# A change to a kernel

A Trainium2 kernel in raw Bass. Each change is traced through the code before it is run; then its result is given, and at the end why.

## The inputs

From the reference program:

~~~python
D_MODEL = 1024
BATCH = 1
SEQ = 512
DEPTH = 2
GRID_W = 64
NA_HEADS = 8
NA_HEAD_DIM = 64
NA_WIN_ROWS = 8
NA_WIN_COLS = 16
NA_W = NA_HEADS * NA_HEAD_DIM
RET_HEADS = 4
RET_QK_DIM = 128
RET_V_DIM = 256
RET_CHUNK = 128
RET_QK_W = RET_HEADS * RET_QK_DIM
RET_V_W = RET_HEADS * RET_V_DIM
ROPE_BASE = 10000.0
IN_SIZES = (NA_W, NA_W, NA_W, RET_QK_W, RET_QK_W, RET_V_W, RET_V_W, D_MODEL, D_MODEL)
IN_SPLITS = tuple(int(s) for s in np.cumsum(IN_SIZES)[:-1])
D_IN = int(sum(IN_SIZES))
D_FF = 2816
CONV_W = 3
PLE_DIM = 256
LN_EPS = 1e-5
GN_EPS = 1e-6
DEEPNORM_ALPHA = (2.0 * DEPTH) ** 0.25
DEEPNORM_BETA = (8.0 * DEPTH) ** -0.25
DEPTH_2 = 1
D_MIX = D_MODEL
D_POOL = D_MIX // 2
D_SSM = D_MIX - D_POOL
POOL_WINDOWS = (2, 4, 8, 16)
N_POOL_GROUPS = len(POOL_WINDOWS)
POOL_GROUP = D_POOL // N_POOL_GROUPS
SSM_GROUP = 16
N_SSM_GROUPS = D_SSM // SSM_GROUP
SSM_STATE = 64
D_FF_2 = -(-8 * D_MODEL // (3 * 256)) * 256
RMS_EPS = 1e-6
DT_MIN = 1e-3
DT_MAX = 1e-1
def setup_inputs(seed=0):
    out = dict(first_inputs(seed))
    for name, value in second_inputs(seed + 1).items():
        if name != "x":
            out[name + "_2"] = value
    return out
def setup_inputs(seed=0):
    import zlib
    import numpy as np
    out = dict(_drawn_inputs(seed))
    spreads = {}
    factors = {'na_rpb': 48.0,
     'ret_decay_b': 21.408,
     'w_branch_a': 5.518,
     'conv_b': 8.0,
     'norm_mix_2': 6.115,
     'pool_scale_2': 6.814,
     'lam_re_2': 64.0,
     'lam_im_2': 42.6,
     'log_dt_2': 43.52,
     'b_re_2': 60.344,
     'b_im_2': 60.392,
     'c_re_2': 59.288,
     'c_im_2': 59.08,
     'b_glu_2': 200.0,
     'norm_ffn_2': 16.581,
     'norm_final_2': 22.443,
     'ret_decay_f': 23.848,
     'ln1_b': 8.0,
     'ln2_b': 8.0}
    for name, (base, spread) in spreads.items():
        noise = np.random.default_rng([zlib.crc32(name.encode()), seed]).standard_normal(out[name].shape)
        drawn = base * np.exp(spread * noise) if base else spread * noise
        out[name] = __import__('jax').numpy.asarray(drawn.astype(out[name].dtype))
    for name, factor in factors.items():
        out[name] = (out[name] * factor).astype(out[name].dtype)
    return out
~~~

## The kernel

This version passes the check below. Parts that the changes do not touch are left out, as marked.

~~~python
import concourse.bass as bass
from concourse import mybir
from contextlib import ExitStack
F32 = mybir.dt.float32
F32R = mybir.dt.float32r
ALU = mybir.AluOpType
ACT = mybir.ActivationFunctionType
P = 128
T = 512
D = 1024
KT = D // P
DEPTH = 2
GRID_W, ROWS, WIN_ROWS, WIN_COLS = 64, 8, 8, 16
NA_HEADS, NA_DH = 8, 64
CB = GRID_W // 16
HB, HC = GRID_W // 8, 8
# ... lines 17 to 22 stand in the diff
ALPHA = (2.0 * DEPTH) ** 0.25
LN_EPS, GN_EPS, RMS_EPS = 1e-5, 1e-6, 1e-6
RING = 4
UT = 8
FIRST_PIECES = ((0, 2), (2, 4), (4, 8))
FIRST_X = ((0, 1), (1, 2), (2, 3), (3, 4), (4, 6), (6, 8))
ATT_U, BR_U, OUT_U, PLE_U, UP_U, DOWN_U = 4 * 12, 2 * 8, 8, 10, 2 * FT, FT
ATT0 = 0
BR0 = ATT0 + ATT_U
OUT0 = BR0 + BR_U
PLE0 = OUT0 + OUT_U
UP0 = PLE0 + PLE_U
DOWN0 = UP0 + UP_U
LAYER_U = DOWN0 + DOWN_U
ATT_R0 = 0
BR_R0 = ATT_R0 + 48
OUT_R0 = BR_R0 + 20
PLE_R0 = OUT_R0 + 8
UP_R0 = PLE_R0 + 8
DOWN_R0 = UP_R0 + 44
LAYER_R = DOWN_R0 + 8
BR_M0 = 0
PLE_M0 = BR_M0 + 4
DOWN_M0 = PLE_M0 + 6
LAYER_M = DOWN_M0 + 6
MIX = DEPTH
MIN_U0, GLU_U0, MS_U0, MP_U0, GU_U0 = 0, 8, 10, 14, 18
MDOWN_U0 = GU_U0 + UP_U
MIX_U = MDOWN_U0 + DOWN_U
MIN_R0, GLU_R0, MS_R0, MP_R0, GU_R0 = 0, 8, 12, 20, 28
MDOWN_R0 = GU_R0 + UP_U
GLU_M0, MS_M0, MP_M0, MDOWN_M0 = 0, 2, 6, 10
N_UNITS = DEPTH * LAYER_U + MIX_U
STREAM_GLU, STREAM_OUT = 8, 10
WINDOWS = (2, 4, 8, 16)
SP_T = 4
SG, SCH, SN = 32, 16, 64
ST = SG * SN // P
BT = 4
NB = T // BT
LAM = SP_T * SN + ST
NORM_C, POOLS_C, SKIP_C, BGLU_C, HALF_C, QUART_C, INV_C = 0, 24, 28, 32, 36, 38, 42
MPAR = INV_C + SP_T * 16
LEVELS = NB.bit_length() - 1
N_POW = LEVELS + BT.bit_length() - 2
QUARTER = 1.5707963267948966
QUARTER_HI = 1.5703125
QUARTER_MID = 0.00048375129699707031
QUARTER_LO = QUARTER - QUARTER_HI - QUARTER_MID
LN2 = 0.6931471805599453
LN2_HI = 0.693359375
LN2_LO = LN2 - LN2_HI
ROUND = 1.5 * 2.0 ** 23
EXP_MAX, EXP_MIN = 88.0, -87.0
OUT_ORDER, OUT_EARLY = (0, 1, 6, 7, 2, 3, 4, 5), 6
DOWN_ORDER, DOWN_EARLY = (0, 1, 7, 2, 3, 4, 5, 6), 7
LN_ADDS = OUT_EARLY - 1 + DOWN_EARLY - 1
EIG_TILE = 14
EXP_C = [1 / 5040, 1 / 720, 1 / 120, 1 / 24, 1 / 6, 1 / 2, 1.0]
SIN_C = [1 / 362880, -1 / 5040, 1 / 120, -1 / 6]
COS_C = [-1 / 3628800, 1 / 40320, -1 / 720, 1 / 24, -1 / 2]
def build(nc, a, out):
    ctx = ExitStack()
    with ctx:
        at = [nc.sbuf_base]
        def place(name, shape, dt=F32, offset=None):
            size = 4
            for s in shape[1:]:
                size *= s
            if offset is None:
                offset, at[0] = at[0], at[0] + (size + 31) // 32 * 32
            return nc.alloc_sbuf_tensor_at(name, shape, dt, offset=offset)
        def sem(name):
            return ctx.enter_context(nc.semaphore(name))
        at[0] = (at[0] + 31) // 32 * 32
        ring_raw = place("ring_raw", [P, RING, UT, P])
        ring_hi = place("ring_hi", [P, RING, UT, P], F32R)
        ring_lo = place("ring_lo", [P, RING, UT, P], F32R)
        stage, w_hi, w_lo = ([x[:, i, :, :] for i in range(RING)] for x in (ring_raw, ring_hi, ring_lo))
        first_raw, first_hi, first_lo = (x[:, 0:2, :, :] for x in (ring_raw, ring_hi, ring_lo))
        xh = place("xh", [P, KT, T], F32R)
        xl = place("xl", [P, KT, T], F32R)
        z_at = at[0]
        z = place("z", [P, KT, T])
        ident = place("ident", [P, P])
        mean_w = place("mean_w", [P, P])
        pick = place("pick", [P, 4, P])
        ln_eps = place("ln_eps", [P, 1])
        warm = place("warm", [P, 1])
        gn_eps = place("gn_eps", [P, 1])
        lnp = place("lnp", [P, DEPTH, 4, KT])
        convp = place("convp", [P, DEPTH, 4, 2 * FT])
        decay = place("decay", [P, 2, DEPTH * RET_H])
        decay_a = place("decay_a", [P, 2 * DEPTH * RET_H])
        decay_b = place("decay_b", [P, 2 * DEPTH * RET_H])
# ... lines 118 to 124 stand in the diff
        conv_b = [place(f"conv_b{i}", [P, T], offset=c_at + 4096 + 2048 * i) for i in range(2)]
        a_at = at[0]
        gates = place("gates", [P, 16, T])
        merged_p = place("merged_p", [P, 16, T], F32R, offset=a_at)
        yb = place("yb", [P, KT, T])
        yb_lo = place("yb_lo", [P, KT, T], F32R, offset=a_at + 32768)
        ya = place("ya", [P, 4, T])
        ya_lo = place("ya_lo", [P, 4, T], F32R, offset=a_at + 49152)
        tmp_at = at[0]
        yb_hi = place("yb_hi", [P, KT, T], F32R)
        ya_hi = place("ya_hi", [P, 4, T], F32R)
        p_at = at[0]
        p_raw = place("p_raw", [P, PLE_T, T])
        p_hi = place("p_hi", [P, PLE_T, T], F32R, offset=a_at + 32768)
        p_lo = place("p_lo", [P, PLE_T, T], F32R, offset=a_at + 36864)
        s_t = place("s_t", [P, 8, KEYS], offset=z_at)
        pr_hi = place("pr_hi", [P, 4, CHUNK], F32R, offset=z_at)
        st_lo = place("st_lo", [P, 2, RET_DV], F32R, offset=z_at + 4096)
        pr_lo = place("pr_lo", [P, 4, CHUNK], F32R, offset=z_at + 8192)
        sg = place("sg", [P, 2, T], offset=z_at + 12288)
        bias = place("bias", [P, 2, KEYS], offset=z_at + 8192)
        bias_raw = place("bias_raw", [P, 2, 3 * P], offset=z_at + 12288)
        masks_raw = [place(f"masks_raw{i}", [P, 3, 3 * P], offset=o) for i, o in enumerate((a_at + 24576, z_at - KT * T * 4))]
        na_q, na_k = (place(f"na_{n}", [P, T], F32R, offset=tmp_at + 2048 * i) for i, n in enumerate("qk"))
        r_v_lo = place("r_v_lo", [P, 4, RET_DV], F32R, offset=tmp_at)
        na_v = place("na_v", [P, CB, P], offset=tmp_at + 4096)
        r_q, r_k = (place(f"r_{n}", [P, T], offset=tmp_at + 6144 + 2048 * i) for i, n in enumerate("qk"))
        r_lo = [place(f"r_{n}_lo", [P, T], F32R, offset=tmp_at + 6144 + 4096 * i) for i, n in enumerate("qk")]
        kd_hi = place("kd_hi", [P, 4, RET_DK], F32R, offset=tmp_at + 4096)
        kd_lo = place("kd_lo", [P, 4, RET_DK], F32R, offset=tmp_at + 8192)
        st_hi = place("st_hi", [P, 2, RET_DV], F32R, offset=tmp_at + 20480)
        r_tmp = place("r_tmp", [P, T], offset=tmp_at + 10240)
        na_lo = [place(f"na_{n}_lo", [P, T], F32R, offset=tmp_at + 12288 + 2048 * i) for i, n in enumerate("qk")]
        r_v = place("r_v", [P, 4, RET_DV], F32R, offset=tmp_at + 12288)
        r_hi = [place(f"r_{n}_hi", [P, T], F32R, offset=tmp_at + 16384 + 2048 * i) for i, n in enumerate("qk")]
# ... lines 160 to 170 stand in the diff
        rstd = place("rstd", [P, T], offset=a_at + 16384)
        p_sig = [place(f"p_sig{i}", [P, T], offset=a_at + 18432 + 2048 * i) for i in range(4)]
        g_hi = place("g_hi", [P, FT, T], F32R, offset=a_at)
        g_lo = place("g_lo", [P, FT, T], F32R, offset=a_at + FT * T * 4)
        at[0] = max(at[0], a_at + 2 * FT * T * 4)
        z_sum_at = at[0]
        z_sum = place("z_sum", [P, T])
        rms_sb = place("rms_sb", [P, T], offset=z_sum_at)
        abar_at = at[0]
        abar = place("abar", [P, 2, SP_T, SN])
        t_s1 = place("t_s1", [P, 4, NB], offset=abar_at)
        st = place("st", [P, 10, ST])
        powers = place("powers", [P, N_POW, 2, ST])
        mpar = place("mpar", [P, MPAR])
        rms_eps = place("rms_eps", [P, 1])
        dt = place("dt", [P, 4, SP_T + ST])
        assert at[0] <= nc.sbuf_usable_end, (at[0], nc.sbuf_usable_end)
        eig_at = a_at + FT * T * 4 + EIG_TILE * T * 4
        eig = [place(f"eig{i}", [P, LAM], offset=eig_at + LAM * 4 * i) for i in range(8)]
        lam = place("lam", [P, 2, LAM], offset=eig_at + LAM * 32)
        int_at = eig_at + LAM * 40
        eig_tmp = place("eig_tmp", [P, LAM], offset=eig_at + LAM * 48)
        dt_tmp = place("dt_tmp", [P, SP_T + ST], offset=a_at + 16384)
        assert LAM * 52 <= (FT - EIG_TILE) * T * 4
        exp2 = place("exp2", [P, LAM], mybir.dt.int32, offset=int_at)
        exp2_dt = place("exp2_dt", [P, SP_T + ST], mybir.dt.int32, offset=a_at + 16384 + 128)
        xh_at = z_at - 2 * KT * T * 4
        c_pow = place("c_pow", [P, ST, 2, BT + 1, 2 * SCH], offset=xh_at)
        ph_c = place("ph_c", [P, ST, NB], offset=xh_at + 20480)
        t_c = [place(f"t_c{i}", [P, ST, 2 * SCH], offset=xh_at + 28672 + 2048 * i) for i in range(2)]
        ph_tc = place("ph_tc", [P, ST, NB // 2], offset=xh_at + 28672)
        b_st = place("b_st", [P, 2, ST, 2 * SCH], offset=xh_at + 28672)
        ph_s = place("ph_s", [P, ST, NB], offset=c_at)
        c_st = place("c_st", [P, 2, ST, 2 * SCH], offset=c_at + 8192)
        ph_ts = place("ph_ts", [P, ST, NB // 2], offset=c_at + 8192)
        run = [place(f"run{i}", [P, T], offset=c_at + 8192 + 2048 * i) for i in range(2)]
        scan_tab = [place(f"scan_tab{i}", [P, 4, NB], offset=c_at + 8192 + 2048 * i) for i in range(2)]
        w_b = place("w_b", [P, BT, 2, SP_T, SN], offset=a_at)
        glu_sig = [place(f"glu_sig{i}", [P, T], offset=a_at + 2048 * i) for i in range(2)]
        rstd_2 = place("rstd_2", [P, T], offset=a_at + 4096)
        w_b2 = place("w_b2", [P, BT, 2, SP_T, 2, SN], offset=a_at + 8192)
        yg_hi = place("yg_hi", [P, SP_T, T], F32R, offset=a_at + 8192)
        yg_lo = place("yg_lo", [P, SP_T, T], F32R, offset=a_at + 16384)
        rstd_1 = place("rstd_1", [P, P], offset=a_at + 24576)
        t_s0 = place("t_s0", [P, 4, NB], offset=a_at + 24576)
        w_pool = place("w_pool", [P, SP_T, P], offset=a_at + 26624)
        t_b = [place(f"t_b{i}", [P, SP_T, SN], offset=a_at + 28672 + 1024 * i) for i in range(2)]
        xm_hi = place("xm_hi", [P, KT, T], F32R, offset=a_at + 32768)
        xm_lo = place("xm_lo", [P, KT, T], F32R, offset=a_at + 49152)
        mix_hi = place("mix_hi", [P, KT, T], F32R, offset=a_at + 32768)
        mix_lo = place("mix_lo", [P, KT, T], F32R, offset=a_at + 49152)
        u_all = place("u_all", [P, KT, T], offset=a_at + 65536)
        sq_1 = [place(f"sq_1{i}", [P, T], offset=a_at + 65536 + 2048 * i) for i in range(KT)]
        sq_2 = [place(f"sq_2{i}", [P, T], offset=a_at + 65536 + 2048 * i) for i in range(4)]
        k_conv = place("k_conv", [P, SP_T, BT, P], offset=a_at + 81920)
        states = [place(f"states{q}", [P, 2, 4, NB], offset=o)
                  for q, o in enumerate((a_at, a_at + 4096, a_at + 28672, xh_at + 28672))]
        sq_3 = [place(f"sq_3{i}", [P, T], offset=c_at + 2048 * i) for i in range(4)]
        out_t = place("out_t", [P, KT, T], offset=xh_at)
        rstd_3 = place("rstd_3", [P, T], offset=xh_at + KT * T * 4)
        silu = [place(f"silu{i}", [P, T], offset=c_at + 2048 * i) for i in range(2)]
        scaled = [place(f"scaled{i}", [P, T], offset=c_at + 8192 + 2048 * i) for i in range(2)]
        hidden = [place(f"hidden{i}", [P, T], offset=c_at + 4096 + 2048 * i) for i in range(2)]
# ... lines 234 to 240 left out
        assert at[0] <= nc.sbuf_usable_end, (at[0], nc.sbuf_usable_end)
# ... lines 242 to 263 left out
        delta_in, masks_in, cos_sin_in = sem("delta_in"), sem("masks_in"), sem("cos_sin_in")
# ... lines 265 to 314 left out
        scan_zero, scan_rates = sem("scan_table_starts"), sem("scan_table_rates")
        u_placed = sem("ssm_input_by_place")
        state_re, state_im = sem("ssm_state_re"), sem("ssm_state_im")
        y_done, y_skip, y_gelu = sem("ssm_y_done"), sem("ssm_y_skip"), sem("ssm_y_gelu")
        yg_hi_s, yg_lo_s, y_ssm = sem("yg_hi"), sem("yg_lo"), sem("y_ssm")
        mix_hi_s, mix_lo_s = sem("mix_hi"), sem("mix_lo")
        silu_done, hidden_done = sem("silu_done"), sem("hidden_done")
        gu_hi, gu_lo = sem("hidden_hi"), sem("hidden_lo")
        dve_passed = sem("dve_passed")
        block = ctx.enter_context(nc.Block())
        def stand(eng, passed):
            eng.sem_inc(passed, 1)
        lam_steps = [0]
        def block_view(ap):
            return ap.rearrange("p (r b c) -> p b r c", r=ROWS, b=CB)
        def key_view(ap):
            return ap.rearrange("p (r b c) -> p b r c", r=ROWS, b=HB)
        def in_key_order(copy, dst, src, done):
            for n, (block, half) in enumerate(((0, 1), (1, 0), (1, 1), (2, 0))):
                part = src[:, :, block * P:(block + 1) * P].rearrange("p m (r h c) -> p m r h c", r=ROWS, h=2)[:, :, :, half, :]
                copy(dst[:, :, 64 * n:64 * n + 64].rearrange("p m (r c) -> p m r c", r=ROWS), part).then_inc(done, 1)
        def key_cols(j):
            return slice(64 if j == 0 else 0, 192 if j == CB - 1 else KEYS)
        def first_key(j):
            return min(max(128 * j - 64, 0), T - KEYS)
        def score_cols(j):
            cols, ahead = key_cols(j), first_key(j) - (128 * j - 64)
            return slice(cols.start - ahead, cols.stop - ahead)
        def score_tile(j, hh):
            return (S_BANK if j < 2 else T_BANK)[hh][:, j % 2 * KEYS:(j % 2 + 1) * KEYS]
        def key_chunks(j):
            return (slice(0, P), j), (slice(P, KEYS), (j + 1) % CB)
        def mask_of(j):
            return 0 if j == 0 else 2 if j == CB - 1 else 1
        def free_before(L, r, i=0):
            return L * (LAYER_R // 2) + i + r // 2 + 1
        def after_result(L, r, i=0):
            return bank_free[r % 2], free_before(L, r, i) + 1
        @block.sync
        def _(sp):
            def load(s, u):
                src = a["w"][u] if isinstance(u, int) else a["w"][bass.ds(u, 1)].rearrange("s p n -> p (s n)")
                sp.dma_start(stage[s][:, :, :].rearrange("p t n -> p (t n)"), src).then_inc(landed[s], 16)
            def load_x(i):
                first, end = FIRST_X[i]
                sp.dma_start(z[:, first:end, :], a["x"][:, first:end, :]).then_inc(x_in[i], 16)
            for i in range(len(FIRST_X)):
                load_x(i)
            load(2, 2)
            load(3, 3)
            sp.dma_start(masks_raw[0][:, :, :], a["masks"]).then_inc(masks_in, 16)
# ... lines 366 to 372 stand in the diff
                sp.dma_start(dst[:], a[src]).then_inc(params_in, 16)
            def load_halves(s, u, half):
                src = a["w"][u:u + 2][:, :, half * 4 * P:(half + 1) * 4 * P].rearrange("s p n -> p s n")
                sp.dma_start(stage[s][:, :, :].rearrange("p (s k) n -> p s (k n)", s=2), src).then_inc(landed[s], 16)
            mix_u = DEPTH * LAYER_U
            with sp.Fori(1, (mix_u + GLU_U0) // RING) as n:
                for s in range(RING):
                    sp.wait_ge(lo_done, n * RING + (s - RING + 1))
                    load(s, n * RING + s)
            for u in range(GLU_U0, GU_U0 + 2):
                s = u % RING
                sp.wait_ge(lo_done, mix_u + u - RING + 1)
                if u < MS_U0:
                    load(s, mix_u + STREAM_GLU + u - GLU_U0)
                elif u < MP_U0:
                    load_halves(s, mix_u + STREAM_OUT + 2 * (u - MS_U0), 1)
                elif u < GU_U0:
                    load_halves(s, mix_u + STREAM_OUT + 2 * (u - MP_U0), 0)
                else:
                    load(s, mix_u + u)
            with sp.Fori((mix_u + GU_U0 + 2) // RING, N_UNITS // RING) as n:
                for s in range(RING):
                    sp.wait_ge(lo_done, n * RING + (s - RING + 1))
                    load(s, n * RING + s)
            for first, end in ((0, 2), (2, 4), (4, 6), (6, 7), (7, 8)):
                sp.wait_ge(normed, MIX * 2 * KT + end)
                sp.dma_start(out[:, first:end, :], out_t[:, first:end, :]).then_inc(out_done, 16)
            sp.wait_ge(out_done, 16 * 5)
        @block.gpsimd
        def _(pool):
            def low_part(n, s):
                pool.wait_ge(hi_done, n * RING + (s + 1))
                pool.tensor_tensor(w_lo[s][:, :, :], stage[s][:, :, :], w_hi[s][:, :, :].bitcast(F32),
                                   ALU.subtract).then_inc(lo_done, 1)
            tt, ts = pool.tensor_tensor, pool.tensor_scalar
            lows = [0]
            def next_low():
                low_part(lows[0] // RING, lows[0] % RING)
                lows[0] += 1
            def step():
                lam_steps[0] += 1
                return lam_step, 1
            def settled():
                return lam_step, lam_steps[0]
            def two_ops(out, in0, scalar, in1, op0, op1):
                tmp = dt_tmp[:, :] if in0.shape[-1] == SP_T + ST else eig_tmp[:, 0:in0.shape[-1]]
                pool.wait_ge(*settled())
                ts(tmp, in0, scalar, None, op0).then_inc(*step())
                pool.wait_ge(*settled())
                tt(out, tmp, in1, op1).then_inc(*step())
# ... lines 423 to 575 left out
            def low_parts(first, end):
                for u in range(first, end):
# ... lines 578 to 646 left out
            def b_powers():
# ... lines 648 to 650 left out
                for n, j in enumerate(range(BT - 2, -1, -1)):
# ... lines 652 to 717 left out
        def _(pe):
            def passes(dst, lhs, rhs, start, stop, swapped=False):
                for n, (i, j) in enumerate(((0, 0), (0, 1), (1, 0))):
# ... lines 721 to 773 left out
            def opening_units(steps):
                keep_busy(8)
                for k in range(KT + 4):
# ... lines 777 to 779 left out
                    for i, low, c in ((0, False, k), (0, True, k - 1), (1, False, second[0] if second else -1), (1, True, k - 4)):
                        if not 0 <= c < KT:
                            continue
                        piece = [n for n, (first, _) in enumerate(FIRST_PIECES) if first == c]
# ... lines 784 to 813 left out
            def attention(L, t, opening=False):
                it = L * 4 + t
                ui, ri = t * 12, t * 6
                def scores():
# ... lines 818 to 821 left out
                    for j in range(CB):
                        keys = slice(first_key(j), first_key(j) + KEYS)
                        for n, (a_, b_) in enumerate(((0, 0), (0, 1), (1, 0))):
# ... lines 825 to 884 left out
                for m in range(4):
                    c = m // 2
                    passes(S_BANK[c][:, m % 2 * CHUNK:(m % 2 + 1) * CHUNK], [v[1][:, m * P:(m + 1) * P] for v in (r_hi, r_lo)],
                           [v[0][:, c * CHUNK:(c + 1) * CHUNK] for v in (r_hi, r_lo)], True, True).then_inc(score_done, 1)
# ... lines 889 to 942 left out
            def ln_moment(dst, tile, first=False, last=False):
                for i in range(4):
                    mm = pe.matmul(dst[32 * i:32 * i + 32, :], mean_w[:, 0:32], tile[:, i * P:(i + 1) * P], start=first, stop=last)
# ... lines 946 to 955 left out
            def square_sum(tile, first, last):
                for i in range(4):
                    mm = pe.matmul(S_BANK[1][32 * i:32 * i + 32, 0:P], mean_w[:, 0:32], tile[:, i * P:(i + 1) * P], start=first, stop=last)
# ... lines 959 to 978 left out
            def out_proj(L):
# ... lines 980 to 987 left out
                def squares_inside(k):
                    if k == 6:
                        pe.wait_ge(bank_free[0], free_before(L, PLE_R0))
                        for c in range(4):
                            pe.wait_ge(squared, n * KT + (c + 1))
                            ln_moment(LN_SQ, sq_out[squares[c]], first=c == 0)
# ... lines 994 to 1004 left out
                ln_moment(LN_SHIFT, z[:, 6, :], first=True)
# ... lines 1006 to 1048 left out
            def down_layer(L):
# ... lines 1050 to 1060 left out
                ln_moment(LN_SQ, z_sum, first=True)
                pe.wait_ge(*after_result(L, DOWN_R0 + KT - 1))
                ln_moment(LN_SHIFT, z[:, 7, :], first=True, last=True).then_inc(shift_done, 1)
# ... lines 1064 to 1225 left out
        def _(act):
# ... lines 1227 to 1243 left out
            def attention(L, t, opening=False):
                it = L * 4 + t
                ui = t * 12
                def decay_powers():
# ... lines 1248 to 1250 left out
                    act.activation(d_tab[:, :], d_tab[:, :], ACT.Exp).then_inc(dtab_ready, 1)
# ... lines 1252 to 1316 left out
                for k, x in enumerate((r_q, r_k)):
# ... lines 1318 to 1391 left out
            def norm(L, which):
# ... lines 1393 to 1404 left out
                elif which:
                    act.wait_ge(dterm, (L * 4 + 4) * 7 + 7)
                    act.activation(d_tab[:, :], d_next[:, :], ACT.Copy).then_inc(dtab_moved, 1)
# ... lines 1408 to 1578 left out
            def load_first(i):
                first, end = FIRST_PIECES[i]
                act.dma_start(first_raw[:, :, first:end, :].rearrange("p s k n -> p s (k n)"),
                             a["w"][0:2][:, :, first * P:end * P].rearrange("s p n -> p s n")).then_inc(first_in[i], 16)
# ... lines 1583 to 1586 left out
            act.dma_start(decay[:], a["decay"]).then_inc(decay_in, 16)
            act.wait_ge(consts_set, 2)
            act.activation(warm[:, :], ln_eps[:, :], ACT.Copy)
            def first_high(n):
                act.wait_ge(landed[n], 16)
                act.activation(w_hi[n][:, :, :], stage[n][:, :, :], ACT.Copy).then_inc(hi_done, 1)
            def first_piece_high(i):
                first, end = FIRST_PIECES[i]
                act.wait_ge(first_in[i], 16)
                act.activation(first_hi[:, :, first:end, :].rearrange("p s k n -> p s (k n)"),
                               first_raw[:, :, first:end, :].rearrange("p s k n -> p s (k n)"), ACT.Copy).then_inc(first_hi_s, 1)
            act.sem_inc(landed[0], 16)
            act.sem_inc(landed[1], 16)
            for k in range(KT):
                for i, (first, _) in enumerate(FIRST_PIECES):
                    if first == k:
                        first_piece_high(i)
                for i, (first, _) in enumerate(FIRST_X):
                    if first == k:
                        act.wait_ge(x_in[i], 16)
                act.activation(xh[:, k, :], z[:, k, :], ACT.Copy).then_inc(x_hi, 1)
            act.sem_inc(hi_done, 2)
            first_high(2)
            attention(0, 0, opening=True)
            for L in range(DEPTH):
                with act.Fori(0 if L else 1, 4) as t:
                    attention(L, t)
                split_branch_inputs(L)
                act.dma_start(p_raw[:, :, :], a["p"][bass.ds(L, 1)].rearrange("s p k n -> p (s k) n")).then_inc(p_in, 16)
                with act.Fori(0, 2) as i:
                    branches(L, i)
                sqrt_table()
                for k in range(KT):
                    round_ahead(L, OUT0 + k)
                    if k == 0:
                        act.wait_ge(p_in, L * 16 + 16)
                        act.activation(p_hi[:, :, :], p_raw[:, :, :], ACT.Copy).then_inc(p_hi_s, 1)
                for c in range(KT):
                    if OUT_ORDER[c] < KT - 1:
                        square_out(L, c)
                if L == 0:
                    act.wait_ge(p_lo_s, 1)
                    act.dma_start(lam[:, :, :], a["lam"]).then_inc(lam_in, 16)
                if L == 0:
                    act.wait_ge(params_in, 32)
                norm(L, 0)
                ple(L)
                with act.Fori(0, FT // 2) as j:
                    up(L, j)
                sqrt_table()
                if L == DEPTH - 1:
# ... lines 1638 to 1644 stand in the diff
                    round_ahead(L, DOWN0 + k)
                    if L == DEPTH - 1 and k == DOWN_U - 4:
                        act.wait_ge(phase_c, LEVELS + 1)
                        act.wait_ge(phase_s, LEVELS + 1)
                        act.dma_start(b_st[:], a["b_st"]).then_inc(b_in, 16)
                    if L < DEPTH - 1 and k == 8:
                        act.wait_ge(masks_in, L * 16 + 32)
                        in_key_order(copied, masks, masks_raw[1], masks_set)
                    if k >= DOWN_U - 2:
                        for c in range(5) if k == DOWN_U - 2 else range(5, KT):
                            if DOWN_ORDER[c] < KT - 1:
                                square_down(L, c)
                norm(L, 1)
            mixer()
        @block.vector
        def _(dve):
            def unit_result(L, u, i=0):
                dve.wait_ge(unit_used, L * LAYER_U + i + (u + 2))
            def decay_table(it, d_tab, d_tmp):
                dve.tensor_copy(lg_now, decay[:, :, bass.ds(it, 1)].rearrange("p d s -> p (d s)")).then_inc(dterm_copy, 1)
                dve.wait_ge(dterm_copy, it + 1)
                dve.tensor_scalar(d_tmp[:, :], delta[:, :], 0.0, lg_now[:, 1:2], ALU.min, ALU.mult).then_inc(dterm, 1)
# ... lines 1667 to 1673 stand in the diff
                dve.wait_ge(decay_step, 3)
                flat = decay[:, :, :].rearrange("p d n -> p (d n)")
                dve.tensor_scalar(decay_b[:, :], flat, 0.0, None, ALU.min).then_inc(decay_step, 1)
                dve.wait_ge(decay_step, 4)
                dve.tensor_tensor(flat, decay_b[:, :], decay_a[:, :], ALU.subtract).then_inc(decay_step, 1)
                dve.wait_ge(decay_step, 5)
            def attention(L, t, opening=False, last=False):
                it = L * 4 + t
                ui, ri = t * 12, t * 6
                def after_score(n):
                    return s_free[n % 2], it * 6 + (n // 2 + 2)
                def mask_scores(p):
                    dve.wait_ge(bias_set, it * 4 + 4)
                    def add_bias(i):
                        cols = key_cols(i // 2)
                        dve.wait_ge(score_done, it * 12 + (i // 4 * 4 + i % 2 + 3))
                        dve.tensor_tensor(s_t[:, i, cols], score_tile(i // 2, i % 2)[:, score_cols(i // 2)],
                                          bias[:, i % 2, cols], ALU.add)\
                            .then_inc(s_free[i % 2], 1)
                    def mask_row_max(i):
                        cols = key_cols(i // 2)
                        dve.wait_ge(*after_score(i))
                        stand(dve, dve_passed)
                        dve.tensor_tensor_reduce(s_t[:, i, cols], s_t[:, i, cols], masks[:, mask_of(i // 2), cols], 1.0, -3.0e38,
                                                 ALU.add, ALU.max, row_max[:, i:i + 1]).then_inc(masked, 1)
                    add_bias(2 * p)
                    add_bias(2 * p + 1)
                    if p == 0:
                        dve.memset(s_t[:, 0:2, 0:64], 0.0)
                        dve.memset(s_t[:, 6:8, 192:KEYS], 0.0)
                    mask_row_max(2 * p)
                    mask_row_max(2 * p + 1)
                def negate_max(g):
                    dve.wait_ge(masked, it * 8 + (4 * g + 4))
                    dve.tensor_scalar(row_nmax[:, 4 * g:4 * g + 4], row_max[:, 4 * g:4 * g + 4], -1.0, None, ALU.mult)\
                        .then_inc(nmax_ready, 1)
                def normalise(g):
                    dve.wait_ge(exp_done, it * 8 + (4 * g + 4))
                    dve.reciprocal(row_inv[:, 4 * g:4 * g + 4], row_sum[:, 4 * g:4 * g + 4]).then_inc(inv_ready, 1)
                    dve.wait_ge(inv_ready, it * 2 + (g + 1))
                    for i in range(4 * g, 4 * g + 4):
                        s = s_t[:, i, key_cols(i // 2)]
                        dve.tensor_scalar(s, s, row_inv[:, i:i + 1], None, ALU.mult).then_inc(p_ready, 1)
                def cross_half(k):
                    half = RET_DK // 2
                    r = 3 + k
                    dve.wait_ge(rope_in, it * 2 + (k + 1))
                    if k:
                        dve.wait_ge(rope_ready, it * 2 + k)
                    dve.tensor_tensor(r_tmp[0:half, :], U_BANK[r % 2][half:P, :], rope[0:half, 1, :], ALU.mult).then_inc(rope_sin, 1)
                    dve.tensor_tensor(r_tmp[half:P, :], U_BANK[r % 2][0:half, :], rope[half:P, 1, :], ALU.mult)\
                        .then_inc(bank_free[r % 2], 1)
                def rotate(k, x):
                    r = 3 + k
                    dve.tensor_tensor(x[:, :], x[:, :], rope[:, 0, :], ALU.mult).then_inc(rope_cos, 1)
                    dve.wait_ge(bank_free[r % 2], free_before(L, r, ri) + 1)
                    dve.wait_ge(rope_sin, it * 2 + (k + 1))
                    dve.wait_ge(rope_cos, it * 2 + (k + 1))
                    dve.tensor_tensor(x[:, :], x[:, :], r_tmp[:, :], ALU.add).then_inc(rope_ready, 1)
                def na_low(i, hi, scale):
                    dve.wait_ge(na_hi, it * 2 + (i + 1))
                    blocks, n, view = (CB, P, block_view) if i == 0 else (HB, 64, key_view)
                    for b in range(blocks):
                        part = slice(b * n, (b + 1) * n)
                        op = dve.scalar_tensor_tensor(out=na_lo[i][:, part].rearrange("p (r c) -> p r c", r=ROWS),
                                                      in0=view(U_BANK[i][:, :])[:, b], scalar=scale,
                                                      in1=hi[:, part].rearrange("p (r c) -> p r c", r=ROWS).bitcast(F32),
                                                      op0=ALU.mult, op1=ALU.subtract)
                    op.then_inc(bank_free[i], 1)
                na_low(0, na_q, NA_DH ** -0.5)
                na_low(1, na_k, 1.0)
                if opening:
                    dve.wait_ge(masks_in, 16)
                    in_key_order(dve.tensor_copy, masks, masks_raw[0], masks_set)
                dve.wait_ge(masks_set, L * 4 + 4)
                mask_scores(0)
                mask_scores(1)
                negate_max(0)
                mask_scores(2)
                mask_scores(3)
                negate_max(1)
                normalise(0)
                dve.wait_ge(cos_sin_in, L * 16 + 16)
                cross_half(0)
                rotate(0, r_q)
                cross_half(1)
                normalise(1)
                rotate(1, r_k)
                for k, x in enumerate((r_q, r_k)):
                    dve.wait_ge(rope_hi, it * 2 + (k + 1))
                    dve.tensor_tensor(r_lo[k][:, :], x[:, :], r_hi[k][:, :].bitcast(F32), ALU.subtract).then_inc(rope_lo, 1)
                if opening:
                    decay_rates()
                    dve.wait_ge(delta_in, 16)
                    decay_table(0, d_tab, d_first_tmp)
                for r in (5, 6):
                    dve.wait_ge(rv_hi, it * 2 + (r - 4))
                    blocks = slice(2 * (r - 5), 2 * (r - 4))
                    dve.tensor_tensor(r_v_lo[:, blocks, :].rearrange("p n c -> p (n c)"), U_BANK[r % 2][:, :],
                                      r_v[:, blocks, :].rearrange("p n c -> p (n c)").bitcast(F32), ALU.subtract)\
                        .then_inc(bank_free[r % 2], 1)
# ... lines 1775 to 1781 stand in the diff
                def keys_low(m):
                    dve.wait_ge(kd_hi_s, it * 4 + 4)
                    dve.scalar_tensor_tensor(out=kd_lo[:, m, :], in0=T_BANK[0][:, m * P:(m + 1) * P],
                                             scalar=d_col[:, KEY_COL[m]:KEY_COL[m] + 1], in1=kd_hi[:, m, :].bitcast(F32),
                                             op0=ALU.mult, op1=ALU.subtract).then_inc(kd_lo_s, 1)
                def decayed_low(m):
                    dve.wait_ge(pr_hi_s, it * 4 + (m + 1))
                    dve.tensor_tensor(pr_lo[:, m, :], pr[:, m, :], pr_hi[:, m, :].bitcast(F32), ALU.subtract).then_inc(pr_lo_s, 1)
                def states_low():
                    dve.wait_ge(st_hi_s, it * 5 + 1)
                    dve.scalar_tensor_tensor(out=st_lo[:, :, :].rearrange("p c n -> p (c n)"), in0=T_BANK[1][:, :],
                                             scalar=RET_DK ** -0.5, in1=st_hi[:, :, :].rearrange("p c n -> p (c n)").bitcast(F32),
                                             op0=ALU.mult, op1=ALU.subtract).then_inc(st_lo_s, 1)
                for m in range(4):
                    decay_scores(m)
                for m in range(4):
                    keys_low(m)
                for m in range(4):
                    decayed_low(m)
                for f in range(2):
                    dve.wait_ge(sig_ready, it * 2 + (f + 1))
                    dve.tensor_tensor(sg[:, f, :], U_BANK[(7 + f) % 2][:, :], sg[:, f, :], ALU.mult)\
                        .then_inc(bank_free[(7 + f) % 2], 1)
                    if f == 0:
                        states_low()
                def join_out(n):
                    dve.wait_ge(o_done, it * 4 + (2 * (n // 2) + 2))
                    part = slice(n % 2 * RET_DV, (n % 2 + 1) * RET_DV)
                    dve.wait_ge(st_hi_s, it * 5 + (n + 2))
                    dve.tensor_tensor(o_n[:, n, :], (O_BANK if n < 2 else Y_BANK)[:, part], o_n[:, n, :], ALU.add).then_inc(o_joined, 1)
                for n in range(5):
                    if n < 4:
                        join_out(n)
                    if n:
                        dve.wait_ge(o_joined, it * 4 + n)
                        dve.bn_stats(gn_st[:, n - 1, :], o_n[:, n - 1, :]).then_inc(gn_stat, 1)
                dve.wait_ge(gn_stat, it * 4 + 4)
                stand(dve, dve_passed)
                for n in range(4):
                    dve.bn_aggr(gn_mv[:, n, :], gn_st[:, n, :]).then_inc(gn_aggr, 1)
                dve.wait_ge(std_ready, it + 1)
                dve.reciprocal(gn_inv, gn_std).then_inc(ginv_ready, 1)
                dve.wait_ge(ginv_ready, it + 1)
                for n in range(4):
                    dve.tensor_scalar(o_n[:, n, :], o_n[:, n, :], gn_mv[:, n, 0:1], gn_inv[:, n:n + 1], ALU.subtract, ALU.mult)\
                        .then_inc(o_norm, 1)
                for f in range(2):
                    dve.wait_ge(ot_done, it * 2 + (f + 1))
                    dve.tensor_tensor(yb[:, bass.ds(t * 2 + f, 1), :].rearrange("p s n -> p (s n)"), T_BANK[f][:, :],
                                      sg[:, f, :], ALU.mult).then_inc(ot_read, 1)
                if not last:
                    decay_table(it + 1, d_tab, d_tmp)
# ... lines 1834 to 1970 left out
            def residual_down(L):
# ... lines 1972 to 1986 left out
                def centre_early():
                    dve.wait_ge(mean_done, n + 1)
                    for c, k in enumerate(DOWN_ORDER):
# ... lines 1990 to 1994 left out
                for m in range(KT):
# ... lines 1996 to 2006 left out
                    if L < DEPTH - 1 and m == 1:
                        dve.wait_ge(delta_in, L * 16 + 32)
                        decay_table(L * 4 + 4, d_next, d_next_tmp)
# ... lines 2010 to 2256 left out
            def first_piece_low(i):
                first, end = FIRST_PIECES[i]
                hi, lo, raw = (x[:, :, first:end, :].rearrange("p s k n -> p s (k n)") for x in (first_hi, first_lo, first_raw))
                dve.wait_ge(first_hi_s, i + 1)
                dve.tensor_tensor(lo, raw, hi.bitcast(F32), ALU.subtract).then_inc(first_lo_s, 1)
            for k in range(KT):
                for i, (first, _) in enumerate(FIRST_PIECES):
                    if first == k:
# ... lines 2265 to 2296 left out
def layer_stream(inp, i):
# ... lines 2298 to 2300 left out
    col = lambda w, m: [w[k, m] for k in range(w.shape[0])]
    q_na, k_na, v_na, q_r, k_r, v_r, g_r, gate = 0, 4, 8, 12, 16, 20, 28, 36
    out = []
    for t in range(4):
        for m in (q_na + t, k_na + t, v_na + t, q_r + t, k_r + t):
            out += col(w_in, m)
        for k in range(KT):
            out += [w_in[k, v_r + 2 * t], w_in[k, v_r + 2 * t + 1]]
        for m in (g_r + 2 * t, g_r + 2 * t + 1, gate + 3 * t, gate + 3 * t + 1, gate + 3 * t + 2):
            out += col(w_in, m)
    for h in range(2):
        for g in range(2):
            out += col(w_in, gate + 12 + 2 * h + g)
        for w in (w_a, w_b):
            for m in range(4):
                out += col(w, 4 * h + m)
    for m in range(KT):
        out += col(w_o, m)
    for w, ms in ((w_pp, range(4)), (w_pg, range(KT)), (w_pp, range(4, KT))):
        for m in ms:
            out += col(w, m)
    for j in range(FT):
        out += col(w_up, j) + col(w_up, FT + j)
    for m in range(KT):
        out += col(w_dn, m)
    return out
def mixer_stream(inp):
    w_in, w_glu, w_o, w_g, w_up, w_dn = (
        weight_tiles(inp[n + "_2"][0]) for n in ("w_in", "w_glu", "w_out", "w_gate", "w_up", "w_down"))
    col = lambda w, m: [w[k, m] for k in range(w.shape[0])]
    out = []
    for m in range(KT):
        out += col(w_in, (m + SP_T) % KT)
    for m in range(SP_T):
        out += col(w_glu, m)
    for m in range(KT):
        out += col(w_o, m)
    for j in range(FT):
        out += col(w_g, j) + col(w_up, j)
    for m in range(KT):
        out += col(w_dn, m)
# ... lines 2342 to 2349 left out
def layout(inp):
# ... lines 2351 to 2377 left out
    a["delta"] = (np.arange(7 * P)[None, :] - 3 * P - np.arange(P)[:, None]).astype(f32)
    masks = np.zeros((P, 3, 3, ROWS, 16), f32)
    for m, j in enumerate((0, 1, CB - 1)):
        q = 16 * j + cols
        first = np.clip(q - WIN_COLS // 2, 0, GRID_W - WIN_COLS)
        key = 16 * (j - 1) + 16 * np.arange(3)[:, None] + cols[None, :]
        ok = (key[None] >= first[:, None, None]) & (key[None] < first[:, None, None] + WIN_COLS)
# ... lines 2385 to 2426 left out
~~~

## The check

Each version is built for the chip and then run in the instruction-level simulator with its race detector on. The run must end, and the outputs must be finite and agree with the reference within bounds. A version can fail by a data race, a semaphore race, a deadlock, NaN or inf, wrong values, a read of memory that it has not written, or a refusal by the build. The simulator fills memory that was never written with NaN and refuses most reads of bytes that still belong to an earlier tile.

## Change 1, to the kernel above

~~~diff
--- before.py
+++ after.py
@@ -17,6 +17,7 @@
 KEYS = 4 * HC * ROWS
 RET_H, RET_DK, RET_DV = 4, 128, 256
 CHUNK = T // 2
+D_FIRST, D_COLS = 3 * P - P - 1, 3 * P + 2
 FF = 2816
 FT = FF // P
 PLE_T = 2
@@ -118,7 +119,7 @@
         at[0] = (at[0] + 127) // 128 * 128
         c_at = at[0]
         rope = place("rope", [P, 2, T])
-        delta = place("delta", [P, 7 * P])
+        delta = place("delta", [P, D_COLS])
         masks = place("masks", [P, 3, KEYS])
         at[0] += 3 * (3 * P - KEYS) * 4
         conv_a = [place(f"conv_a{i}", [P, T], offset=c_at + 2048 * i) for i in range(2)]
@@ -160,11 +161,11 @@
         pt = place("pt", [P, 8, KEYS], offset=tmp_at + 20480)
         o_n = place("o_n", [P, 4, RET_DV], offset=tmp_at + 23552)
         pr = place("pr", [P, 4, CHUNK], offset=tmp_at + 23552)
-        d_tmp = place("d_tmp", [P, 7 * P], offset=tmp_at + 23552)
-        d_tab = place("d_tab", [P, 7 * P])
-        d_first_tmp = place("d_first_tmp", [P, 7 * P], offset=a_at + 40960)
-        d_next = place("d_next", [P, 7 * P], offset=z_at - 4096)
-        d_next_tmp = place("d_next_tmp", [P, 7 * P], offset=z_at - 8192)
+        d_tmp = place("d_tmp", [P, D_COLS], offset=tmp_at + 23552)
+        d_tab = place("d_tab", [P, D_COLS])
+        d_first_tmp = place("d_first_tmp", [P, D_COLS], offset=a_at + 40960)
+        d_next = place("d_next", [P, D_COLS], offset=z_at - 4096)
+        d_next_tmp = place("d_next_tmp", [P, D_COLS], offset=z_at - 8192)
         m_tmp = [place(f"m_tmp{i}", [P, T], offset=z_at + 2048 * i) for i in range(2)]
         sq = [place(f"sq{i}", [P, T], offset=a_at + 8192 + 2048 * i) for i in range(4)]
         sq_out = [place(f"sq_out{i}", [P, T], offset=tmp_at + 2048 * i) for i in range(KT)]
@@ -366,7 +367,7 @@
             for dst, src in ((ident, "ident"), (pick, "pick")):
                 sp.dma_start(dst[:], a[src]).then_inc(pe_params_in, 16)
             sp.dma_start(rope[:, :, :], a["rope"]).then_inc(cos_sin_in, 16)
-            sp.dma_start(delta[:, :], a["delta"]).then_inc(delta_in, 16)
+            sp.dma_start(delta[:, :], a["delta"][:, D_FIRST:D_FIRST + D_COLS]).then_inc(delta_in, 16)
             sp.dma_start(dt[:, 0, :], a["log_dt"]).then_inc(log_dt_in, 16)
             sp.dma_start(mpar[:, :], a["mpar"]).then_inc(mpar_in, 16)
             for dst, src in ((lnp, "lnp"), (convp, "convp")):
@@ -1638,7 +1639,7 @@
                     act.dma_start(c_st[:], a["c_st"]).then_inc(c_in, 16)
                 else:
                     act.wait_ge(g_lo_s, (L + 1) * FT)
-                    act.dma_start(delta[:, :], a["delta"]).then_inc(delta_in, 16)
+                    act.dma_start(delta[:, :], a["delta"][:, D_FIRST:D_FIRST + D_COLS]).then_inc(delta_in, 16)
                     act.dma_start(masks_raw[1][:, :, :], a["masks"]).then_inc(masks_in, 16)
                     act.dma_start(rope[:, :, :], a["rope"]).then_inc(cos_sin_in, 16)
                 for k in range(DOWN_U):
@@ -1667,7 +1668,7 @@
                 dve.tensor_scalar(d_tab[:, :], delta[:, :], 0.0, lg_now[:, 0:1], ALU.max, ALU.mult).then_inc(dterm, 1)
                 dve.wait_ge(dterm, it * 7 + 2)
                 dve.tensor_tensor(d_tab[:, :], d_tab[:, :], d_tmp[:, :], ALU.subtract).then_inc(dterm, 1)
-                for i, (col, d, sign) in enumerate(((511, 0, 1.0), (256, 1, -1.0), (512, 1, 1.0), (255, 0, -1.0))):
+                for i, (col, d, sign) in enumerate(((256, 0, 1.0), (1, 1, -1.0), (257, 1, 1.0), (0, 0, -1.0))):
                     dve.tensor_scalar(d_col[:, 2 * i:2 * i + 2], delta[:, col:col + P + 1:P], sign, lg_now[:, d:d + 1],
                                       ALU.mult, ALU.mult).then_inc(dterm, 1)
             def decay_rates():
@@ -1775,7 +1776,7 @@
                 dve.wait_ge(dtab_ready, it * 2 + 1)
                 def decay_scores(m):
                     dve.wait_ge(score_done, it * 12 + (8 + m // 2 * 2 + 2))
-                    first = (3 - m) * P + m // 2 * CHUNK
+                    first = (3 - m) * P + m // 2 * CHUNK - D_FIRST
                     dve.scalar_tensor_tensor(out=pr[:, m, :], in0=S_BANK[m // 2][:, m % 2 * CHUNK:(m % 2 + 1) * CHUNK],
                                              scalar=RET_DK ** -0.5, in1=d_tab[:, first:first + CHUNK], op0=ALU.mult, op1=ALU.mult)\
                         .then_inc(s_free[m % 2], 1)
~~~

### Trace

1. The diff, hunk by hunk.
 - Constants: `D_FIRST, D_COLS = 3 * P - P - 1, 3 * P + 2`, which is 255 and 386.
 - `delta` shrinks from 896 to 386 columns, inside the block that begins at `c_at`.
 - `d_tmp`, `d_tab`, `d_first_tmp`, `d_next`, `d_next_tmp` shrink to 386 columns.
 - SP's load of `delta` reads columns 255 to 640 of the DRAM table; semaphore `delta_in`.
 - ACT's reload of `delta` between layers does the same.
 - `decay_table`: the four `d_col` start columns become 256, 1, 257, 0.
 - `decay_scores`: `first` loses `D_FIRST`.

2. DRAM slice. `a["delta"]` is made from `np.arange(7 * P)`, 896 columns, and 255 + 386 = 641 lies inside it. Source and destination are both 128 by 386, and each load still increments `delta_in` by 16. The waits of 16 and of `L * 16 + 32` keep their counts.

3. `d_col` columns. Old starts minus 255: 511 gives 256, 256 gives 1, 512 gives 257, 255 gives 0. The slice `col:col + P + 1:P` takes two columns: 256 and 384, 1 and 129, 257 and 385, 0 and 128. The largest is 385 and the last column is 385. The order of the four entries, their direction index and their sign are unchanged, so the values match.

4. `decay_scores`, with CHUNK = 256.
 - m = 0: 384 + 0 - 255 = 129, covering 129 to 384.
 - m = 1: 256 - 255 = 1, covering 1 to 256.
 - m = 2: 128 + 256 - 255 = 129.
 - m = 3: 0 + 256 - 255 = 1.

 Every window is within 386 columns and names the same source columns as before. The full-width operations (`d_tab[:, :]` with `delta[:, :]` and `d_tmp[:, :]`, the Exp, the copy `d_tab` from `d_next`) have equal widths on all operands. The arithmetic of the narrowing is sound.

5. Buffers with explicit offsets. `d_tmp` at `tmp_at+23552`, `d_first_tmp`, `d_next` and `d_next_tmp` only get shorter at the same place. `d_tab` follows `p_raw`: from `a_at`, gates 32768, yb 16384, ya 8192, yb_hi 16384, ya_hi 8192, p_raw 4096 give 86016. It now ends at 87584 rather than 89600. `at[0] = max(at[0], a_at + 2 * FT * T * 4)` lifts the pointer to `a_at` + 90112 in both versions, so the later buffers keep their distance from `a_at`.

6. The block at `c_at`. `place` without an offset advances by the size rounded to 32. Before: rope 2 * 512 * 4 = 4096, delta 896 * 4 = 3584, masks 3 * 256 * 4 = 3072, and the line `at[0] += 3 * (3 * P - KEYS) * 4` adds 1536. The sum is 12288. After: 4096 + 1568 (1544 rounded up) + 3072 + 1536 = 10272. The next lines, `conv_a` and `conv_b`, use offsets and do not advance the pointer; then `a_at = at[0]`. So `a_at` moves from `c_at` + 12288 to `c_at` + 10272.

7. Question: do the overlays at `c_at` still fit below `a_at`?
 - `conv_a` and `conv_b` end at 8192; they fit.
 - `ph_s` is 16 * 128 * 4 = 8192 and fits; `sq_3` ends at 8192 and fits.
 - `c_st` starts at `c_at` + 8192 with 2 * 16 * 32 * 4 = 4096 bytes and ends at 12288.
 - `ph_ts`, 16 * 64 * 4 = 4096, ends at 12288.
 - `run[1]`, `scan_tab[1]` and `scaled[1]` each cover 10240 to 12288.

 The last five now run 2016 bytes past `a_at`. Formerly they ended exactly on it.

8. Who lives in `a_at` to `a_at` + 2016 when these are used? `g_hi = place("g_hi", [P, FT, T], F32R, offset=a_at)`, whose tile 0 is the first 2048 bytes; also `w_b`, `states[0]` and `glu_sig[0]` in the mixer.

 The earliest printed use is in ACT's layer loop. After `up(L, j)` for every j and `sqrt_table()`, the lines are `if L == DEPTH - 1:` and `act.dma_start(c_st[:], a["c_st"]).then_inc(c_in, 16)`, with nothing between them. At L = 1 this DMA writes bytes `c_at` + 8192 to 12288, so it overwrites columns 0 to 503 of `g_hi[:, 0, :]`. The up stage has just filled `g_hi` for the FT down-projection units, for which ACT starts `round_ahead(L, DOWN0 + k)` right after the DMA.

9. Is any order possible between that DMA and TensorE's reads of `g_hi` tile 0? The DMA is issued without a wait on PE's down matmuls, and those follow ACT's later rounding of the down weights for all 22 units. `c_in` marks the arrival of `c_st`, not the release of `g_hi`. The body of `down_layer` that reads `g_hi` is left out, but the buffer's FT tiles and `DOWN_U = FT` fix its use. The Trainium skill's SBUF page says DMA and engine accesses use separate ports, so nothing in the memory holds one behind the other. Even an unseen wait on `c_in` would only put the reads after the damage. The write and the first of these reads are unordered on every schedule.

10. Layer 0, for anything met earlier. `masks` now covers 5664 to 8736 and `delta` 4096 to 5640; `conv_b` at 4096 to 8192 lies over both, as it lay over both before. `delta` and `rope` are reloaded after `act.wait_ge(g_lo_s, (L + 1) * FT)`, and `masks` is rebuilt at k = 8 of down. No printed layer-0 buffer from `c_at` reaches past 10272, so this stage closes.

11. Later places, briefly: the mixer's `ph_ts`, `run[1]`, `scan_tab[1]` and `scaled[1]` meet `w_b`, `states[0]` or `g_hi` in the same 2016 bytes. They come after the `c_st` load.

12. Weighing: the index arithmetic is correct, but shrinking `delta` pulls `a_at` under overlays that needed 12288 bytes. The first conflict is the `c_st` DMA against PE's first reads of `g_hi` tile 0 in layer 1's down projection, unordered on every schedule. Wrong values would follow from the same overlap, but the race detector should meet the unordered pair first. The forecast is a data race.

Verdict before the run: it fails with a data race (chance of passing: 4 in 100).

### Result

The version failed with a data race.

~~~text
RaceCondition: Single-core race (core 0)
WRITE(c_st_168) without proper synchronization with prior op READ(g_hi_137) which is PE instruction #8094, but this WRITE is only synchronized with PE instructions through #8091. The current op is SDMA packets on HWDGE queue of Activation (qActDynamicHW) engines 0,1,2,3,4,5,6,7,8,9,10,11,12,13,14,15 (#18 on engine 0).
Prior Instruction I-5860 :  PE Matmult out=[dt.float32@psum_set:[[4096, 128], [1, 512]]] in=[dt.float32r@g_hi_137_set:[[11264, 128], [1, 512]], dt.float32r@ring_lo_51_set+2048:[[4096, 128], [1, 128]]] start_tensor_calc=False stop_tensor_calc=False tile_size=(128, 128) tile_position=(0, 0) 
Current Instruction I-9838 : ACT DMACopy out=[dt.float32@c_st_168_set:[[1024, 128], [1, 1024]]] in=[dt.float32@in_c_st_set:[[1024, 128], [1, 1024]]] queue=qActDynamicHW mode=Copy oob_is_err=True cce_op=AluOpType.bypass single_packet=False ant_dge_precooked=True  update:S[x_in0_then_c]+=16
~~~

## Trying a fix

Steps 6 to 9 found this fault. `c_st`, 4096 bytes from `c_at` + 8192, reaches 2016 bytes into `g_hi` at the moved `a_at`. The write is ordered only through PE #8091, while matmul #8094 reads `g_hi`. The repair must restore those 2016 bytes; placed before `masks`, they also restore its address.

~~~diff
--- before.py
+++ after.py
@@ -121,4 +121,5 @@
         rope = place("rope", [P, 2, T])
         delta = place("delta", [P, D_COLS])
+        at[0] += (7 * P - D_COLS) * 4 // 32 * 32
         masks = place("masks", [P, 3, KEYS])
         at[0] += 3 * (3 * P - KEYS) * 4
~~~

The added line gives 510 * 4 = 2040, rounded down to 2016. `masks` then starts at 4096 + 1568 + 2016 = 7680, and `a_at` is again `c_at` + 12288, where `c_st`, `ph_ts`, `run[1]`, `scan_tab[1]` and `scaled[1]` end. The space total returns to the passing version's, and no count changes. The narrow tables keep their starts. What remains is a left-out use of the old columns or width, which seems unlikely. Chance of passing: 93 in 100.

The patched version passed the check.

The run confirms that restoring the 2016 bytes removes the overlap; the patched version was not run on a chip. This cures the fault and adds no order. It gives up the space saved in this block, while the narrower loads and tables stay. "The narrow tables keep their starts" holds against the passing version only; against the failing one, `d_tmp`, `d_tab` and `d_first_tmp` move back up with `a_at`. "The repair must restore those 2016 bytes" is too strict: placing the five overlays where they fit would also part them from `g_hi`. The try's view that left-out uses of the old width are unlikely was a guess.

## Why change 1 failed

Two accesses to the same bytes need an order between them when at least one is a write. Before the change, the 12288-byte block kept `c_st` clear of `g_hi`. A chip would probably be harmed (not run): the weight stream goes through `w_dn` one output column at a time, so later output columns should read tile 0 of `g_hi` again after `c_st` overwrites it.

The trace in hindsight. The forecast was right. Steps 6 to 9 decided it: the 2016-byte move and the `c_st` load over `g_hi` tile 0.

Step 5 is false in "only get shorter at the same place": `d_tmp` and `d_first_tmp` hang on `tmp_at` and `a_at`, so they moved down 2016 bytes.

Step 9 is false in "those follow ACT's later rounding of the down weights for all 22 units": the ring holds `RING` = 4 units, so the first down matmuls cannot wait until all 22 units are rounded. How far ACT rounds ahead of them stands in left-out lines.

Step 9 rested on the left-out bodies of `down_layer` and `round_ahead`; the message settles that PE reads `g_hi` unordered with the write. The further overlaps of step 11 are gone in the patched version.

To carry over. When a buffer placed by a running pointer changes size, recompute every later base, and check each overlay at a fixed offset in that block against the new start of the next block and the accesses to what lives there.
